# A change to a kernel

A Trainium2 kernel in Tile. Each change is traced through the code before it is run; then its result is given, and at the end why.

## The inputs

From the reference program:

~~~python
D_MODEL = 1024
BATCH = 1
SEQ = 1024
DEPTH = 1
DEC_BATCH = 1
DEC_SEQ = 1024
PAST_LEN = 128
ATT_HEADS = 8
HEAD_DIM = 64
ATT_WIDTH = ATT_HEADS * HEAD_DIM
SSM_WIDTH = D_MODEL - ATT_WIDTH
SSM_GROUP_CH = 16
SSM_GROUPS = SSM_WIDTH // SSM_GROUP_CH
SSM_STATE = 64
MIX_WIDTH = ATT_WIDTH + SSM_WIDTH
IN_COLS = 3 * ATT_WIDTH + SSM_WIDTH
D_FF = 4 * D_MODEL
PLE_DIM = 256
NUM_BUCKETS = 32
REL_MAX_DISTANCE = 1024
DIL_WINDOWS = (128, 512, 2048)
DIL_RATES = (1, 4, 16)
DT_MIN = 0.001
DT_MAX = 0.1
RMS_EPS = 1e-6
NEG_INF = -1e30
kernel_name = 'hybrid_s5_dilated_attention_encoder'
_first_inputs = setup_inputs
_narrow_inputs = setup_inputs
~~~

The reference program's inputs, by name, type and shape:

~~~text
x_prompt: float32 [1, 1024, 1024]
x_sample: float32 [1, 1024, 1024]
p_prompt: float32 [1, 1, 1024, 256]
p_sample: float32 [1, 1, 1024, 256]
rel_bias: float32 [32, 8]
g_mix: float32 [1, 1024]
w_in: float32 [1, 1024, 2048]
ssm_a_re: float32 [1, 2, 32, 64]
ssm_a_im: float32 [1, 2, 32, 64]
ssm_log_dt: float32 [1, 2, 32]
ssm_b_re: float32 [1, 2, 32, 64, 16]
ssm_b_im: float32 [1, 2, 32, 64, 16]
ssm_c_re: float32 [1, 2, 32, 16, 64]
ssm_c_im: float32 [1, 2, 32, 16, 64]
ssm_d: float32 [1, 32, 16]
w_glu: float32 [1, 512, 512]
b_glu: float32 [1, 512]
g_att_out: float32 [1, 512]
g_ssm_out: float32 [1, 512]
w_out: float32 [1, 1024, 1024]
g_mlp: float32 [1, 1024]
w_mlp1: float32 [1, 1024, 4096]
w_mlp2: float32 [1, 4096, 1024]
g_ple: float32 [1, 1024]
w_ple_gate: float32 [1, 1024, 1024]
w_ple_proj: float32 [1, 256, 1024]
g_final: float32 [1024]
~~~

## The kernel

This version passes the check below. Parts that the changes do not touch are left out, as marked.

~~~python
import math
from contextlib import ExitStack
import concourse.bass as bass
import concourse.tile as tile
from concourse import mybir
from concourse._compat import with_exitstack
from concourse.masks import make_identity
F32 = mybir.dt.float32
F32R = mybir.dt.float32r
BF16 = mybir.dt.bfloat16
I32 = mybir.dt.int32
AF = mybir.ActivationFunctionType
ALU = mybir.AluOpType
PSUM = bass.MemoryType.PSUM
P = 128
S = 1024
D = 1024
NG = 32
NCK = 128
# ... lines 20 to 39 left out
    eng.tensor_tensor(t1, a_re, b_re, op=ALU.mult)
    eng.tensor_tensor(t2, a_im, b_im, op=ALU.mult)
    eng.tensor_tensor(o_re, t1, t2, op=ALU.subtract)
    eng.tensor_tensor(t1, a_re, b_im, op=ALU.mult)
    eng.tensor_tensor(t2, a_im, b_re, op=ALU.mult)
    eng.tensor_tensor(o_im, t1, t2, op=ALU.add)
def ssm_params(nc, c, pool, ps, ident, a_re, a_im, log_dt, b_re, b_im, c_re, c_im, d, mask16):
    v = nc.vector
    W = NG
    def t(name, shape=None):
# ... lines 50 to 52 left out
    raw = t("p_raw", [2, P])
# ... lines 54 to 56 left out
    pst = ps.tile([P, 4, P], F32, tag="gp", name="p_ps")
    for i in range(2):
        nc.tensor.transpose(pst[:, i], raw[:, i], ident)
    are = t("p_are")
# ... lines 61 to 68 left out
    v.tensor_tensor(mag, are, dt, op=ALU.mult)
    exp_accurate(nc, pool, mag, mag, W)
    sg = t("p_sg", [1])
# ... lines 72 to 93 left out
    t1, t2 = t("p_t1", [4, W]), t("p_t2", [4, W])
# ... lines 95 to 110 left out
    v.tensor_tensor(x1, are, are, op=ALU.mult)
# ... lines 112 to 115 left out
    v.tensor_tensor(x1, am1, are, op=ALU.mult)
# ... lines 117 to 125 left out
    for src, pv, pwt in ((pw_re, pv_re, pwt_re), (pw_im, pv_im, pwt_im)):
# ... lines 127 to 137 left out
    w1, w2, w3 = t("p_w1", [W, 8]), t("p_w2", [W, 8]), t("p_w3", [W, 8])
    def b8(x):
        return x.unsqueeze(2).to_broadcast([P, W, 8])
    v.tensor_tensor(w1, pwt_re, b8(rot_re), op=ALU.mult)
    v.tensor_tensor(w2, pwt_im, b8(rot_im), op=ALU.mult)
    v.tensor_tensor(w3, w1, w2, op=ALU.subtract)
    v.tensor_tensor(w1, pwt_re, b8(rot_im), op=ALU.mult)
    v.tensor_tensor(w2, pwt_im, b8(rot_re), op=ALU.mult)
    v.tensor_tensor(pwt_im, w1, w2, op=ALU.add)
# ... lines 147 to 157 left out
class Ssm:
    def __init__(self, nc, tabs, pool, ps, pk, ident, b_re, b_im, c_re, c_im, d, mask16, u_scr, y_scr):
        self.nc, self.tabs, self.pool, self.ps, self.pk, self.ident = nc, tabs, pool, ps, pk, ident
        self.io = (b_re, b_im, c_re, c_im, d)
        self.mask16, self.u_scr, self.y_scr = mask16, u_scr, y_scr
        self.st = {}
    def t(self, name, shape, tag=None, bufs=1):
# ... lines 165 to 175 left out
    def inputs(self, b):
        nc, t, v, g0 = self.nc, self.t, self.nc.vector, 4 * b
        b_re, b_im = self.io[0:2]
        _, _, _, _, pwt_re, pwt_im, _, fre, fim = self.tabs
# ... lines 180 to 195 left out
        w1 = t("s_w1", [4, 8, 16], "s_a")
# ... lines 197 to 203 left out
    def head(self, b):
        nc, t, v, e, g0 = self.nc, self.t, self.nc.vector, self.nc.gpsimd, 4 * b
        rho = self.tabs[6]
        u, _, wt = self.st["in", b]
# ... lines 208 to 210 left out
            pw = self.ps.tile([P, 4, P], F32, tag="gp", name="s_pw")
# ... lines 212 to 214 left out
        r0 = t("s_r0", [8, NCK])
# ... lines 216 to 220 left out
        t1, t2 = t("s_t1", [4, 256]), t("s_t2", [4, 256])
        for g in range(0, 4, 2):
            for i, dst in enumerate((bre, bim)):
                pb = self.ps.tile([P, 2, 256], F32, tag="gp", name="s_pb")
# ... lines 225 to 230 left out
        v.tensor_tensor(q4(t2), q4(bim), S_, op=ALU.mult)
        v.tensor_tensor(t1, t1, t2, op=ALU.subtract)
        v.tensor_tensor(q4(t2), q4(bre), S_, op=ALU.mult)
        v.tensor_tensor(q4(bim), q4(bim), C_, op=ALU.mult)
        v.tensor_tensor(bim, bim, t2, op=ALU.add)
# ... lines 236 to 238 left out
        for src, dst in ((t1, bre), (bim, t2)):
# ... lines 240 to 255 left out
    def outputs(self, b):
        nc, t, v, g0 = self.nc, self.t, self.nc.vector, 4 * b
        ps, ident = self.pk, self.ident
        _, _, c_re, c_im, d = self.io
        _, _, pv_re, pv_im, _, _, _, _, _ = self.tabs
# ... lines 261 to 278 left out
        pre = pv_re[:, g0:g0 + 4].unsqueeze(3).to_broadcast(sh)
        pim = pv_im[:, g0:g0 + 4].unsqueeze(3).to_broadcast(sh)
        v.tensor_tensor(vre, cre, pre, op=ALU.mult)
# ... lines 282 to 284 left out
        v.tensor_tensor(v1, cim, pre, op=ALU.mult)
# ... lines 286 to 317 left out
    def back(self, b):
# ... lines 319 to 327 left out
        e.tensor_tensor(t1, t1, x, op=ALU.add)
        v.tensor_tensor(bim, bim, sre, op=ALU.subtract)
    def tail(self, b):
        nc, t, g0 = self.nc, self.t, 4 * b
        u = self.st["in", b][0]
        vre, vim, tt = self.st["out", b]
        _, bim, t1, _ = self.st["h", b]
        y = t("s_y", [4, 256], "s_t2")
        for g in range(0, 4, 2):
            py = self.ps.tile([P, 2, 256], F32, tag="gp", name="s_py")
# ... lines 338 to 359 left out
def rstd_newton(nc, ss, n_feat, shape, tags, names):
    v = nc.vector
    a, r, q = (pl.tile([P] + shape, F32, tag=tag, name=names + x) for (pl, tag), x in zip(tags, "arq"))
    v.tensor_scalar(a, ss, 1.0 / n_feat, 1e-6, op0=ALU.mult, op1=ALU.add)
    v.tensor_scalar(r.bitcast(I32), a.bitcast(I32), -0.5, 1597463007.0, op0=ALU.mult, op1=ALU.add)
    for _ in range(3):
        if shape == [1]:
# ... lines 367 to 370 left out
        v.tensor_scalar(q, q, -0.5, 1.5, op0=ALU.mult, op1=ALU.add)
        v.tensor_tensor(r, r, q, op=ALU.mult)
    return r
class Act:
    def __init__(self, pool, nk=8, tag="act", bufs=None):
        self.hi, self.lo = {}, {}
        for th in range(2):
            for kq in range(nk // 4):
                for d, n in ((self.hi, "h"), (self.lo, "l")):
                    d[kq, th] = pool.tile([P, 4, 512], F32R, tag=f"{tag}{th}", name=f"{tag}{n}{kq}{th}")
    def rhs(self, k, th):
        return self.hi[k // 4, th][:, k % 4], self.lo[k // 4, th][:, k % 4]
    def lhs(self, k, T):
        c = slice(P * (T % 4), P * (T % 4) + P)
        return self.hi[k // 4, T // 4][:, k % 4, c], self.lo[k // 4, T // 4][:, k % 4, c]
    def put(self, nc, kq, T, ps):
        c = slice(P * (T % 4), P * (T % 4) + P)
        hi, lo = self.hi[kq, T // 4][:, :, c], self.lo[kq, T // 4][:, :, c]
        nc.scalar.copy(hi, ps)
        return nc.vector.tensor_tensor(lo, ps, hi.bitcast(F32), op=ALU.subtract)
def mm3(nc, out, l, r, first, last):
    nc.tensor.matmul(out, l[0], r[0], start=first, stop=False)
    nc.tensor.matmul(out, l[0], r[1], start=False, stop=False)
    nc.tensor.matmul(out, l[1], r[0], start=False, stop=last)
class Weights:
    def __init__(self, nc, raw, pool, lo_eng):
        self.nc, self.raw, self.pool, self.lo_eng = nc, raw, pool, lo_eng
    def load(self, src, shape, eng=None):
        nc = self.nc
        eng = eng or self.lo_eng
        w = self.raw.tile([P] + shape, F32, tag="raw", name="wraw")
        hi = self.pool.tile([P] + shape, F32R, tag="wh", name="whi")
        lo = self.pool.tile([P] + shape, F32R, tag="wl", name="wlo")
        nc.sync.dma_start(out=w, in_=src)
        nc.scalar.copy(hi, w)
        eng.tensor_tensor(lo, w, hi.bitcast(F32), op=ALU.subtract)
        return hi, lo
    def cols(self, w, c0, nk=8, eng=None):
        return self.load(w[:, c0:c0 + P].rearrange("(k p) c -> p k c", p=P), [nk, P], eng)
    def rows(self, w, k0, c0, width=512):
        return self.load(w[P * k0:P * k0 + 2 * P, c0:c0 + width].rearrange("(k p) c -> p k c", p=P), [2, width])
def tok_rows(ap, T):
    return ap[P * T:P * T + P]
NL = 896
LOAD_AHEAD = 300
def bias_lines(nc, pool, ps, rel_bias, onehot, maskadd, lines):
    oh = pool.tile([P, NL], F32, name="oh")
    rb = pool.tile([P, P], F32, name="rb")
    ma = pool.tile([8, NL], F32, name="ma")
    ln = pool.tile([8, NL], F32, name="ln")
    nc.sync.dma_start(out=oh, in_=onehot)
    nc.sync.dma_start(out=ma, in_=maskadd)
    nc.vector.memset(rb, 0.0)
    nc.sync.dma_start(out=rb[0:32, 0:8], in_=rel_bias)
    for i in range(2):
        c = slice(448 * i, 448 * i + 448)
        pl = ps.tile([P, 448], F32, tag="gp", name="b_ps")
# ... lines 428 to 448 stand in the diff
            last = act.put(nc, kq, T0 + t, pt)
    return last
class PhaseA:
    def __init__(self, nc, tc, ctx, g_mix, w_in, ident, scr):
        self.nc, self.w_in, self.ident, self.scr = nc, w_in, ident, scr
        def pool(name, bufs, **k):
            return ctx.enter_context(tc.tile_pool(name=name, bufs=bufs, reuse_waits="tile", **k))
        self.wraw = pool("Ar", 4)
        self.one = pool("A", 1)
        self.actp = pool("Aa", 4)
        self.wp = pool("Aw", 5)
        self.zp = pool("Az", 3)
        self.sm = pool("As", 4)
        self.pt = pool("Ap", 2, space=PSUM)
        self.pg = pool("Ag", 3, space=PSUM)
        self.pk = pool("Ak", 1, space=PSUM)
        self.pp = pool("Agp", 2, space=PSUM)
        self.gbc = self.one.tile([P, D], F32, name="gmix")
        self.g_mix = g_mix
        self.last = None
        self.W = Weights(nc, self.wraw, self.wp, nc.vector)
    def norm(self, x, xp=None, groups=(4, 4), loads=(), mid=None):
        nc = self.nc
        act = Act(self.actp)
        T = 0
        for gi, n in enumerate(groups):
            if mid and gi == 1:
                mid()
            xts = []
            for t in range(n):
                xt = xp.tile([P, D], F32, tag="xt", name="xt") if xp else self.wraw.tile([P, D], F32, tag="raw", name="xt")
                nc.sync.dma_start(out=xt, in_=tok_rows(x, T + t))
# ... lines 481 to 487 stand in the diff
        return self.W.cols(self.w_in, 1536 + P * f, eng=eng)
    def fm(self, act, th, wb):
        o = self.pg.tile([P, 512], F32, tag="g", name="ag")
        for k in range(8):
            mm3(self.nc, o, (wb[0][:, k], wb[1][:, k]), act.rhs(k, th), k == 0, k == 7)
        return o
    def u(self, s, act, wbs):
        nc, scr = self.nc, self.scr
        for th in range(2):
            for f in range(4):
                o = self.fm(act, th, wbs[f])
                us = self.zp.tile([P, 8, 64], F32, tag="zh", name="us")
                nc.scalar.copy(us, o.rearrange("p (c s) -> p s c", s=8))
                for g in range(8):
                    nc.sync.dma_start(out=scr["u"][8 * f + g, :, :, s, 64 * th:64 * th + 64].rearrange("s h c -> h s c"),
                                      in_=us[16 * g:16 * g + 16])
    def wqk(self, pp):
        return [(nm, i, 2 * pp + k, self.W.cols(self.w_in, 512 * i + P * (2 * pp + k)))
                for k in range(2) for i, nm in enumerate(("zq", "zk"))]
    def qk(self, s, act, between, ws=None):
        nc, scr = self.nc, self.scr
        for pp in range(2):
            if pp or ws is None:
                ws = self.wqk(pp)
            for th in range(2):
                between(2 * pp + th)
                c = slice(512 * th, 512 * th + 512)
                for nm, i, p, wb in ws:
                    o = self.fm(act, th, wb)
                    hi = self.zp.tile([P, 512], F32R, tag="zh", name="zh")
                    lo = self.zp.tile([P, 512], F32R, tag="zl", name="zl")
                    sc = 0.125 if i == 0 else 1.0
                    nc.scalar.activation(hi, o, AF.Copy, scale=sc)
                    nc.vector.scalar_tensor_tensor(lo, o, sc, hi.bitcast(F32), op0=ALU.mult, op1=ALU.subtract)
                    nc.sync.dma_start(out=scr[nm, s, p][0][:, c], in_=hi.bitcast(F32))
                    nc.sync.dma_start(out=scr[nm, s, p][1][:, c], in_=lo.bitcast(F32))
    def v(self, s, act, between=None):
        nc, scr = self.nc, self.scr
        wbs = [self.W.rows(self.w_in, 2 * i, 1024) for i in range(4)]
        for T in range(8):
            if between and T == 4:
                between()
            o = self.pg.tile([P, 512], F32, tag="g", name="ag")
            for k in range(8):
                wb = wbs[k // 2]
                mm3(nc, o, act.lhs(k, T), (wb[0][:, k % 2], wb[1][:, k % 2]), k == 0, k == 7)
            hi = self.zp.tile([P, 512], F32R, tag="zh", name="vh")
            lo = self.zp.tile([P, 512], F32R, tag="zl", name="vl")
            nc.scalar.copy(hi, o)
            nc.vector.tensor_tensor(lo, o, hi.bitcast(F32), op=ALU.subtract)
            for i, t in enumerate((hi.bitcast(F32), lo.bitcast(F32))):
                dst = scr["zv", s][i]
                nc.sync.dma_start(out=dst[64 + P * T:64 + P * T + P], in_=t)
                if T == 0:
                    nc.sync.dma_start(out=dst[0:64], in_=t[0:64])
                if T == 7:
                    nc.sync.dma_start(out=dst[1088:1152], in_=t[64:128])
class PhaseB:
    def __init__(self, nc, tc, ctx, ident, scr):
        self.nc, self.tc, self.ident, self.scr = nc, tc, ident, scr
        def pool(name, bufs, **k):
            return ctx.enter_context(tc.tile_pool(name=name, bufs=bufs, reuse_waits="tile", **k))
        self.per = [pool("Bq0", 1)]
        self.bp = pool("Bb", 2)
        self.sp = pool("Bs", 3)
        self.ptp = pool("Bpt", 3)
        self.vp = pool("Bv", 2)
        self.op = pool("Bo", 1)
        self.ap = pool("Ba", 1)
        self.sm = pool("Bsm", 2)
        self.per.append(pool("Bq1", 1))
        self.ps_s = pool("Bps", 2, space=PSUM)
        self.ps_t = pool("Bpt2", 2, space=PSUM)
        self.ps_o = pool("Bpo", 2, space=PSUM)
        self.ps_x = pool("Bpx", 1, space=PSUM)
        self.ps_g = pool("Bpg", 1, space=PSUM)
    def pair(self, s, p, n):
        nc, scr, ident = self.nc, self.scr, self.ident
        v = nc.vector
        vc, v64, q, k = [], [], [], []
        with self.tc.high_priority(offset=LOAD_AHEAD):
            for h in range(2):
                t = self.per[n % 2].tile([P, S], F32R, tag=f"q{h}", name=f"q{h}")
                r = slice(64 * h, 64 * h + 64)
                for hl in range(2):
                    nc.sync.dma_start(out=t[64 * hl:64 * hl + 64].bitcast(F32), in_=scr["zq", s, p][hl, r])
                q.append(t)
                ks = []
                for hl in range(2):
                    t = self.per[n % 2].tile([P, S], F32R, tag=f"k{h}{hl}", name=f"k{h}{hl}")
                    for i in range(2):
                        nc.sync.dma_start(out=t[64 * i:64 * i + 64].bitcast(F32), in_=scr["zk", s, p][hl, r])
                    ks.append(t)
                k.append(ks)
            for hl in range(2):
                zv = scr["zv", s][hl][:, P * p:P * p + P]
                a = self.vp.tile([P, 4, 2, P], F32R, tag=f"vc{hl}", name=f"vc{hl}")
# ... lines 585 to 587 left out
                vc.append(a)
# ... lines 589 to 601 left out
        for blk in range(8):
            isA, b = blk < 4, blk % 4
            po = self.ps_o.tile([P, 2, 256], F32, tag="po", name="po")
            for h in range(2):
                pss = self.ps_s.tile([P, 2, 256], F32, tag="ps", name="pss")
# ... lines 607 to 630 left out
                pt = self.ps_t.tile([P, 4, P], F32, tag="pt", name="pt")
# ... lines 632 to 636 left out
                lo = self.ptp.tile([P, 4, P], F32R, tag="ptl", name="ptl")
# ... lines 638 to 640 left out
                if isA:
# ... lines 642 to 644 left out
                    for n_, (j, sl, oc) in enumerate(seq):
                        l = [vv[hl][:, j] for hl in range(2)]
                        r = [x[:, sl].rearrange("p a c -> p (a c)") for x in (hi, lo)]
                        mm3(nc, out[:, oc], l, r, n_ == 0, n_ == 2)
                else:
                    for kt in range(2):
                        l = [vc[hl][:, b, kt] for hl in range(2)]
                        r = [x[:, 2 * kt:2 * kt + 2].rearrange("p a c -> p (a c)") for x in (hi, lo)]
                        mm3(nc, out, l, r, kt == 0, kt == 1)
            for h in range(2):
                rows = slice(64 * h, 64 * h + 64)
                if isA:
                    nc.scalar.copy(ota[rows, 256 * b:256 * b + 256], po[rows, h])
                else:
                    nc.scalar.copy(otb[rows, b:S:4], po[rows, h])
        sd = scr["st", s, p]
        nc.sync.dma_start(out=sd, in_=stb.rearrange("p r k h f -> p (r k h f)"))
        sx = self.sm.tile([P, 4, 2, 2, 2], F32, tag="sx", name="sx")
# ... lines 663 to 666 left out
        m = self.sm.tile([P, 2, 8], F32, tag="m", name="m")
        ea = self.sm.tile([P, 2, 8], F32, tag="ea", name="ea")
        eb = self.sm.tile([P, 2, 8], F32, tag="eb", name="eb")
        dn = self.sm.tile([P, 2, 8], F32, tag="dn", name="dn")
        v.tensor_tensor(tk(m), tk(sta[:, 0]), sx[:, :, 0], op=ALU.min)
        v.tensor_tensor(ea, m, sta[:, 0], op=ALU.subtract)
        v.tensor_tensor(tk(eb), tk(m), sx[:, :, 0], op=ALU.subtract)
        nc.scalar.activation(ea, ea, AF.Exp)
        nc.scalar.activation(eb, eb, AF.Exp)
        v.tensor_tensor(dn, ea, sta[:, 1], op=ALU.mult)
        v.tensor_tensor(tk(m), tk(eb), sx[:, :, 1], op=ALU.mult)
        v.tensor_tensor(dn, dn, m, op=ALU.add)
        v.reciprocal(dn, dn)
        v.tensor_tensor(ea, ea, dn, op=ALU.mult)
        v.tensor_tensor(eb, eb, dn, op=ALU.mult)
        at = self.ap.tile([P, 8, 2, 64], F32, tag="at", name="at")
        tb = self.ap.tile([P, 4, 2, 64], F32, tag="tb", name="tb")
        for tq in range(2):
            for src, w, dst in ((ota, ea, at[:, 4 * tq:4 * tq + 4]), (otb, eb, tb)):
                px = self.ps_x.tile([P, 4, P], F32, tag="px", name="px")
                for i in range(4):
                    T = 4 * tq + i
                    nc.tensor.transpose(px[:, i], src[:, P * T:P * T + P], ident)
                ww = w[:, :, 4 * tq:4 * tq + 4].rearrange("p h t -> p t h").unsqueeze(3).to_broadcast([P, 4, 2, 64])
                v.tensor_tensor(dst, px.rearrange("p t (h e) -> p t h e", h=2), ww, op=ALU.mult)
            nc.gpsimd.tensor_tensor(at[:, 4 * tq:4 * tq + 4], at[:, 4 * tq:4 * tq + 4], tb, op=ALU.add)
        nc.sync.dma_start(out=scr["att", s][:, :, P * p:P * p + P].rearrange("t p e -> p t e"),
                          in_=at.rearrange("p t h e -> p t (h e)"))
class Glu:
    def __init__(self, nc, tc, ctx, io, ones, scr, ps):
        self.nc, self.io, self.ones, self.scr, self.ps = nc, io, ones, scr, ps
        def pool(name, bufs, **k):
            return ctx.enter_context(tc.tile_pool(name=name, bufs=bufs, reuse_waits="tile", side="right", **k))
        self.one = pool("G1", 1)
        self.two = pool("G2", 2)
        self.W = Weights(nc, self.two, self.two, nc.gpsimd)
        self.cols = self.one.tile([P, 8], F32, name="cols")
        nc.sync.dma_start(out=self.cols[:, 0:4], in_=io["b_glu"].rearrange("(f p) -> p f", p=P))
        nc.sync.dma_start(out=self.cols[:, 4:8], in_=io["g_ssm_out"].rearrange("(f p) -> p f", p=P))
        nc.vector.tensor_scalar(self.cols, self.cols, 0.5, None, op0=ALU.mult)
    def run(self, s):
        nc, io, scr, cols = self.nc, self.io, self.scr, self.cols
        v = nc.vector
        gt = []
        C0 = math.sqrt(2.0 / math.pi)
        for f in range(4):
            yt = self.two.tile([P, 8, NCK], F32, tag="yt", name="yt")
            nc.sync.dma_start(out=yt, in_=scr["y"][8 * f:8 * f + 8, :, :, s].rearrange("g h t c -> (g h) t c"))
            g_ = self.one.tile([P, S], F32, tag=f"g{f}", name=f"g{f}")
            z = yt.rearrange("p s c -> p (s c)")
            e = self.one.tile([P, S], F32, tag="ge", name="ge")
            nc.gpsimd.tensor_tensor(e, z, z, op=ALU.mult)
            nc.gpsimd.tensor_scalar(e, e, 8 * 0.044715 * C0, 2 * C0, op0=ALU.mult, op1=ALU.add)
            nc.gpsimd.tensor_tensor(e, e, z, op=ALU.mult)
            nc.scalar.activation(e, e, AF.Tanh)
            v.scalar_tensor_tensor(g_.rearrange("p (c s) -> p s c", s=8), e.rearrange("p (s c) -> p s c", s=8), 1.0, yt,
                                   op0=ALU.add, op1=ALU.mult)
            gt.append(g_)
        for th in range(2):
            c = slice(512 * th, 512 * th + 512)
            hi = self.one.tile([P, 4, 512], F32R, tag="ghi", name="ghi")
            lo = self.one.tile([P, 4, 512], F32R, tag="glo", name="glo")
            for f in range(4):
                nc.gpsimd.tensor_copy(hi[:, f], gt[f][:, c])
                nc.gpsimd.tensor_tensor(lo[:, f], gt[f][:, c], hi[:, f].bitcast(F32), op=ALU.subtract)
            sq = self.one.tile([P, 512], F32, tag="sq", name="sq")
            for f in range(4):
                wb = self.W.cols(io["w_glu"], P * f, 4)
                o = self.ps.tile([P, 512], F32, tag="gp", name="glu")
                for k in range(4):
                    mm3(nc, o, (wb[0][:, k], wb[1][:, k]), (hi[:, k], lo[:, k]), k == 0, k == 3)
                sg = self.two.tile([P, 512], F32, tag="sg", name="sg")
                nc.scalar.activation(sg, o, AF.Tanh, bias=cols[:, f:f + 1], scale=0.5)
                v.scalar_tensor_tensor(gt[f][:, c], sg, 1.0, gt[f][:, c], op0=ALU.add, op1=ALU.mult)
                if f == 0:
                    nc.gpsimd.tensor_tensor(sq, gt[f][:, c], gt[f][:, c], op=ALU.mult)
                else:
                    nc.gpsimd.tensor_tensor(sg, gt[f][:, c], gt[f][:, c], op=ALU.mult)
                    nc.gpsimd.tensor_tensor(sq, sq, sg, op=ALU.add)
            o = self.ps.tile([P, 512], F32, tag="gp", name="ssq")
            nc.tensor.matmul(o, self.ones, sq, start=True, stop=True)
            r = rstd_newton(nc, o, 2048, [512], [(self.one, "ra"), (self.one, "rr"), (self.one, "rq")], "g")
# ... lines 749 to 887 stand in the diff
    c = ctx.enter_context(tc.tile_pool(name="const", bufs=1))
    ident = c.tile([P, P], F32, name="ident")
    make_identity(nc, ident)
    ones = c.tile([P, P], F32, name="ones")
    nc.gpsimd.memset(ones, 1.0)
    m16 = c.tile([16, 16], F32, name="m16")
    scr = {"u": tc.dram_tile([NG, 8, 16, 2, NCK], F32, name="u_scr"),
           "y": tc.dram_tile([NG, 16, 8, 2, NCK], F32, name="y_scr"),
           "lines": tc.dram_tile([8, P, NL], F32, name="lines")}
    for s in range(2):
        scr["zv", s] = tc.dram_tile([2, 1152, 512], F32, name=f"zv{s}")
        scr["att", s] = tc.dram_tile([8, P, 512], F32, name=f"att{s}")
        scr["ssm", s] = tc.dram_tile([4, P, S], F32, name=f"ssm{s}")
        for p in range(4):
            scr["st", s, p] = tc.dram_tile([P, 32], F32, name=f"st{s}{p}")
            for nm in ("zq", "zk"):
                scr[nm, s, p] = tc.dram_tile([2, P, S], F32, name=f"{nm}{s}{p}")
    xs, ps_, ys = (io["x_prompt"], io["x_sample"]), (io["p_prompt"], io["p_sample"]), (y_prompt, y_sample)
    ssm_in = [io[n] for n in ("ssm_b_re", "ssm_b_im", "ssm_c_re", "ssm_c_im", "ssm_d")]
    with ExitStack() as ab:
        keep = ab.enter_context(tc.tile_pool(name="keep", bufs=1))
        right = ExitStack()
        with ExitStack() as as_:
            A = PhaseA(nc, tc, as_, io["g_mix"], io["w_in"], ident, scr)
            ps_gp = A.pp
            with tc.tile_pool(name="prep", bufs=1, side="right", reuse_waits="tile") as prep:
                with tc.tile_pool(name="x", bufs=8, side="right", reuse_waits="tile") as xp:
                    wbs = []
                    eng = nc.gpsimd
                    def first():
                        nc.sync.dma_start(out=A.gbc, in_=io["g_mix"].partition_broadcast(P))
                        wbs.append(A.wu(0, eng))
                    act = A.norm(xs[1], xp, (2, 2, 4), (first, lambda: wbs.append(A.wu(1, eng)),
                                                        lambda: wbs.extend((A.wu(2, eng), A.wu(3, eng)))))
                    after = A.last
                    A.u(1, act, wbs)
                    act = A.norm(xs[0], xp)
                    A.u(0, act, [A.wu(f, eng) for f in range(4)])
                nc.sync.dma_start(out=m16, in_=io["m16"])
                hold = ab.enter_context(ExitStack())
                hold.enter_context(tc.issue_after(after.ins if hasattr(after, "ins") else after))
                tabs = ssm_params(nc, keep, prep, ps_gp, ident, io["ssm_a_re"], io["ssm_a_im"], io["ssm_log_dt"],
                                  *ssm_in, m16)
                bias_lines(nc, prep, ps_gp, io["rel_bias"], io["onehot"], io["maskadd"], scr["lines"])
                hold.close()
            ssmp = right.enter_context(tc.tile_pool(name="ssm", bufs=1, side="right", reuse_waits="tile"))
            M = Ssm(nc, tabs, ssmp, ps_gp, A.pk, ident, *ssm_in, m16, scr["u"], scr["y"])
            M.step(0)
            A.v(0, act, lambda: M.step(1))
            A.qk(0, act, lambda p: M.step(2 + p) if p < 3 else None)
            ws = []
            act = A.norm(xs[1], mid=lambda: ws.extend(A.wqk(0)))
            A.qk(1, act, lambda p: M.step(5 + p) if p < 3 else None, ws)
            A.v(1, act)
        right.close()
        with ExitStack() as bs:
            B = PhaseB(nc, tc, bs, ident, scr)
            G = None
            for n in range(8):
                B.pair(n // 4, n % 4, n)
                if n in (4, 6):
                    if G is None:
                        gs = bs.enter_context(ExitStack())
                        G = Glu(nc, tc, gs, io, ones, scr, B.ps_g)
                    G.run((n - 4) // 2)
    with ExitStack() as cs:
        C = PhaseC(nc, tc, cs, io, ident, scr)
        for s in range(2):
            C.run(s, xs[s], ps_[s], ys[s])
_INS = ["x_prompt", "x_sample", "p_prompt", "p_sample", "rel_bias", "g_mix", "w_in", "ssm_a_re", "ssm_a_im",
        "ssm_log_dt", "ssm_b_re", "ssm_b_im", "ssm_c_re", "ssm_c_im", "ssm_d", "w_glu", "b_glu", "g_att_out",
        "g_ssm_out", "w_out", "g_mlp", "w_mlp1", "w_mlp2", "g_ple", "w_ple_gate", "w_ple_proj", "g_final"]
# ... lines 960 to 978 left out
def kernel(**inputs):
# ... lines 980 to 986 left out
    arrays, io = {}, {}
# ... lines 988 to 992 left out
        elif name not in ("rel_bias", "g_final", "onehot", "maskadd", "m16"):
            ap = ap[0]
        io[name] = ap
# ... lines 996 to 1000 left out
~~~

## The check

Each version is built for the chip and then run in the instruction-level simulator with its race detector on. The run must end, and the outputs must be finite and agree with the reference within bounds. A version can fail by a data race, a semaphore race, a deadlock, NaN or inf, wrong values, a read of memory that it has not written, or a refusal by the build. The simulator fills memory that was never written with NaN and refuses most reads of bytes that still belong to an earlier tile. Tile gives a tile its slot at its first write; tiles of one tag take their slots in the order in which the code first writes them, while other ready work may be reordered; a deadlock over slots is found when the kernel is built.

## Change 1, to the kernel above

~~~diff
--- before.py
+++ after.py
@@ -428,21 +428,19 @@
         nc.tensor.matmul(pl, rb, oh[:, c], start=True, stop=True)
         nc.vector.tensor_tensor(ln[:, c], pl[0:8], ma[:, c], op=ALU.add)
     nc.sync.dma_start(out=lines, in_=ln.unsqueeze(1).to_broadcast([8, P, NL]))
-def rstd_rows(nc, pools, srcs, n):
-    junk, small = pools
+def rstd_rows(nc, small, srcs, n, junks):
     m = len(srcs)
     ss = small.tile([P, m], F32, tag="ss", name="ss")
     for i, src in enumerate(srcs):
-        j = junk.tile([P, n], BF16, tag="junk", name="junk")
-        nc.scalar.activation(j, src, AF.Square, accum_out=ss[:, i:i + 1])
+        nc.scalar.activation(junks[i], src, AF.Square, accum_out=ss[:, i:i + 1])
     return rstd_newton(nc, ss, n, [m], [(small, "na"), (small, "nr"), (small, "nq")], "n")
-def norm_to_act(nc, pools, ps, ident, act, T0, srcs, dsts, gbc, nk=8):
-    r = rstd_rows(nc, pools, srcs, nk * P)
+def norm_to_act(nc, small, ps, tag, ident, act, T0, srcs, dsts, gbc, nk=8, junks=None):
+    r = rstd_rows(nc, small, srcs, nk * P, junks or dsts)
     last = None
     for t, (src, dst) in enumerate(zip(srcs, dsts)):
         nc.vector.scalar_tensor_tensor(dst, src, r[:, t:t + 1], gbc, op0=ALU.mult, op1=ALU.mult)
         for kq in range(nk // 4):
-            pt = ps.tile([P, 4, P], F32, tag="tp", name="n_ps")
+            pt = ps.tile([P, 4, P], F32, tag=tag, name="n_ps")
             for i in range(4):
                 k = 4 * kq + i
                 nc.tensor.transpose(pt[:, i], dst[:, P * k:P * k + P], ident)
@@ -481,7 +479,8 @@
                 xts.append(xt)
             if loads:
                 loads[gi]()
-            self.last = norm_to_act(nc, (self.one, self.sm), self.pt, self.ident, act, T, xts, xts, self.gbc)
+            junks = [self.one.tile([P, D], BF16, tag="junk", name="junk") for _ in range(n)]
+            self.last = norm_to_act(nc, self.sm, self.pt, "tp", self.ident, act, T, xts, xts, self.gbc, 8, junks)
             T += n
         return act
     def wu(self, f, eng=None):
@@ -749,139 +748,213 @@
             for f in range(4):
                 v.scalar_tensor_tensor(gt[f][:, c], gt[f][:, c], cols[:, 4 + f:5 + f], r, op0=ALU.mult, op1=ALU.mult)
                 nc.sync.dma_start(out=scr["ssm", s][f, :, c], in_=gt[f][:, c])
+class Blocks:
+    def __init__(self, pool):
+        self.b = {(i, j): pool.tile([P, 4, 512], F32, tag=f"act{i}", name=f"blk{i}{j}") for i in range(2) for j in range(2)}
+    def put(self, nc, kq, T, ps):
+        return nc.scalar.copy(self.b[T // 4, kq][:, :, P * (T % 4):P * (T % 4) + P], ps)
 class PhaseC:
     def __init__(self, nc, tc, ctx, io, ident, scr):
         self.nc, self.io, self.ident, self.scr = nc, io, ident, scr
         def pool(name, bufs, **k):
             return ctx.enter_context(tc.tile_pool(name="C" + name, bufs=bufs, reuse_waits="tile", **k))
-        self.raw = pool("raw", 4, side="right")
-        self.wp = pool("w", 6, side="right")
+        self.bp = pool("b", 1, side="right")
+        self.sp = pool("s", 2, side="right")
+        self.ops = pool("o", 3, side="right")
+        self.actp = pool("a", 4)
         self.hp = pool("h", 1)
-        self.actp = pool("a", 4)
-        self.hidp = pool("hid", 3)
-        self.scp = pool("sc", 2)
+        self.raw = pool("raw", 3)
+        self.wp = pool("w", 10)
         self.gp = pool("g", 1)
-        self.rp = pool("r", 2)
-        self.sm = pool("s", 4)
+        self.sm = pool("n", 4)
         self.pm1 = pool("p1", 3, space=PSUM)
-        self.pm2 = pool("p2", 3, space=PSUM)
-        self.pt = pool("pt", 2, space=PSUM)
-        self.W = Weights(nc, self.raw, self.wp, nc.gpsimd)
+        self.pm2 = pool("p2", 5, space=PSUM)
     def gvec(self, src, n):
         g = self.gp.tile([P, D], F32, tag="gbc", name="gbc")
         self.nc.sync.dma_start(out=g[:, 0:n], in_=src.partition_broadcast(P))
         return g[:, 0:n]
-    def norm(self, h, g):
+    def norm(self, h, g, a):
         gb = self.gvec(g, D)
-        a = Act(self.actp)
         for T in range(0, 8, 4):
-            fts = [self.scp.tile([P, D], F32, tag="sc", name="ft") for _ in range(4)]
-            norm_to_act(self.nc, (self.gp, self.sm), self.pt, self.ident, a, T, h[T:T + 4], fts, gb)
+            fts = [self.sp.tile([P, D], F32, tag="s", name="ft") for _ in range(4)]
+            junks = [self.raw.tile([P, D], BF16, tag="raw", name="junk") for _ in range(4)]
+            norm_to_act(self.nc, self.sm, self.pm1, "m1", self.ident, a, T, h[T:T + 4], fts, gb, 8, junks)
         return a
+    def split(self, pool, tag, src, shape, lo_eng):
+        hi = pool.tile([P] + shape, F32R, tag=tag[0], name="hi")
+        lo = pool.tile([P] + shape, F32R, tag=tag[1], name="lo")
+        self.nc.scalar.copy(hi, src)
+        lo_eng.tensor_tensor(lo, src, hi.bitcast(F32), op=ALU.subtract)
+        return hi, lo
+    def product(self, a, b):
+        nc = self.nc
+        banks = [self.pm2.tile([P, 512], F32, tag="m2", name="m2") for _ in range(4)]
+        nk = a.shape[1]
+        for k in range(nk):
+            ah, al = self.split(self.ops, ("ah", "al"), a[:, k], [512], nc.vector)
+            bh, bl = self.split(self.ops, ("bh", "bl"), b[k // 2][:, k % 2], [512], nc.gpsimd)
+            for t in range(4):
+                c = slice(P * t, P * t + P)
+                mm3(nc, banks[t], (ah[:, c], al[:, c]), (bh, bl), k == 0, k == nk - 1)
+        return banks
+    def strassen(self, A, s1, s2, B, t2, read):
+        nc = self.nc
+        v, g = nc.vector, nc.gpsimd
+        def each(out, x, y):
+            for o, p, q in zip(out, x, y):
+                g.tensor_tensor(o, p, q, op=ALU.subtract)
+        read(1, self.product(A[0, 0], B[0, 0]))
+        each(B[0, 0], B[0, 1], B[0, 0])
+        each(t2, B[1, 1], B[0, 0])
+        read(2, self.product(A[0, 1], B[1, 0]))
+        v.tensor_tensor(s1, A[1, 0], A[1, 1], op=ALU.add)
+        v.tensor_tensor(s2, s1, A[0, 0], op=ALU.subtract)
+        read(6, self.product(s2, t2))
+        read(5, self.product(s1, B[0, 0]))
+        v.tensor_tensor(A[0, 1], A[0, 1], s2, op=ALU.subtract)
+        each(B[0, 1], B[1, 1], B[0, 1])
+        read(3, self.product(A[0, 1], B[1, 1]))
+        v.tensor_tensor(A[1, 0], A[0, 0], A[1, 0], op=ALU.subtract)
+        each(B[1, 0], B[1, 0], t2)
+        read(7, self.product(A[1, 0], B[0, 1]))
+        read(4, self.product(A[1, 1], B[1, 0]))
+    def rows(self, w, tag, r0):
+        t = self.bp.tile([P, 2, D], F32, tag=tag, name=tag)
+        self.nc.sync.dma_start(out=t, in_=w[r0:r0 + 2 * P].rearrange("(k p) c -> p k c", p=P))
+        return [t[:, :, 512 * l:512 * l + 512] for l in range(2)]
+    def square_weights(self, w):
+        u = {(j, m): self.rows(w, ("b", "a")[m] + str(j), 512 * j + 256 * m) for m in range(2) for j in range(2)}
+        B = {(j, l): [u[j, m][l] for m in range(2)] for j in range(2) for l in range(2)}
+        t2 = [self.bp.tile([P, 2, 512], F32, tag="t2", name="t2"), self.sp.tile([P, 2, 512], F32, tag="s", name="t2b")]
+        return B, t2
+    def sums(self):
+        return [self.actp.tile([P, 4, 512], F32, tag="act1", name=f"s{i}") for i in range(2)]
+    def into_h(self, h, u2, new, last):
+        nc = self.nc
+        v = nc.vector
+        def add(T, l, x, eng):
+            o = h[T][:, 512 * l:512 * l + 512]
+            eng.tensor_tensor(o, o, x, op=ALU.add)
+        dst = {1: [(0, 0)], 2: [(0, 0)], 6: [], 5: [(0, 1), (4, 1)], 3: [(0, 1)], 7: [(4, 1), (4, 0)], 4: [(4, 0)]}
+        def read(i, banks):
+            for t in range(4):
+                if i == 1 and new:
+                    nc.scalar.copy(u2[:, t], banks[t])
+                elif i in (1, 6):
+                    v.tensor_tensor(u2[:, t], u2[:, t], banks[t], op=ALU.add)
+                for T0, l in dst[i]:
+                    add(T0 + t, l, banks[t], v)
+            if i == 6 and last:
+                for T0, l in ((4, 1), (0, 1), (4, 0)):
+                    for t in range(4):
+                        add(T0 + t, l, u2[:, t], nc.gpsimd)
+        return read
     def run(self, s, x, p, y):
-        nc, io, scr, W, ident = self.nc, self.io, self.scr, self.W, self.ident
+        nc, io, scr, ident = self.nc, self.io, self.scr, self.ident
         v = nc.vector
-        rp, hidp, pm1, pm2 = self.rp, self.hidp, self.pm1, self.pm2
-        mix = Act(self.actp)
+        pm1 = self.pm1
+        B, t2 = self.square_weights(io["w_out"])
+        mix = Blocks(self.actp)
         gatt = self.gvec(io["g_att_out"], 512)
-        for th in range(2):
-            c = slice(512 * th, 512 * th + 512)
-            for f in range(4):
-                st = rp.tile([P, 512], F32, tag="r", name="st")
-                nc.sync.dma_start(out=st, in_=scr["ssm", s][f, :, c])
-                hi, lo = mix.hi[1, th][:, f], mix.lo[1, th][:, f]
-                nc.scalar.copy(hi, st)
-                v.tensor_tensor(lo, st, hi.bitcast(F32), op=ALU.subtract)
-            for T in range(4 * th, 4 * th + 4, 2):
-                ats = [rp.tile([P, 512], F32, tag="r2", name="at") for _ in range(2)]
+        for i in range(2):
+            c = slice(512 * i, 512 * i + 512)
+            for T in range(4 * i, 4 * i + 4, 2):
+                ats = [self.raw.tile([P, 512], F32, tag="raw", name="at") for _ in range(2)]
+                ft = self.sp.tile([P, 2, 512], F32, tag="s", name="aft")
                 for t in range(2):
                     nc.sync.dma_start(out=ats[t], in_=scr["att", s][T + t])
-                norm_to_act(nc, (self.gp, self.sm), self.pt, ident, mix, T, ats, ats, gatt, 4)
+                norm_to_act(nc, self.sm, pm1, "m1", ident, mix, T, ats, [ft[:, 0], ft[:, 1]], gatt, 4)
+            nc.sync.dma_start(out=mix.b[i, 1], in_=scr["ssm", s][:, :, c].rearrange("f p c -> p f c"))
         h = []
         for T in range(8):
             ht = self.hp.tile([P, D], F32, tag=f"h{T}", name=f"h{T}")
             nc.sync.dma_start(out=ht, in_=tok_rows(x, T))
             h.append(ht)
-        for nb in range(2):
-            wbs = [W.rows(io["w_out"], 2 * i, 512 * nb) for i in range(4)]
-            c = slice(512 * nb, 512 * nb + 512)
-            for T in range(8):
-                o = pm2.tile([P, 512], F32, tag="m2", name="wo")
-                for k in range(8):
-                    wb = wbs[k // 2]
-                    mm3(nc, o, mix.lhs(k, T), (wb[0][:, k % 2], wb[1][:, k % 2]), k == 0, k == 7)
-                v.tensor_tensor(h[T][:, c], h[T][:, c], o, op=ALU.add)
-        fa = self.norm(h, io["g_mlp"])
-        for ch in range(16):
-            w1 = [W.cols(io["w_mlp1"], 256 * ch + P * i) for i in range(2)]
-            w2 = [W.rows(io["w_mlp2"], 2 * ch, 512 * i) for i in range(2)]
-            hid = []
-            for th in range(2):
-                hi = hidp.tile([P, 2, 512], F32R, tag="hh", name="hh")
-                lo = hidp.tile([P, 2, 512], F32R, tag="hl", name="hl")
-                for i in range(2):
+        u2 = self.hp.tile([P, 4, 512], F32, tag="u2", name="u2")
+        self.strassen(mix.b, *self.sums(), B, t2, self.into_h(h, u2, True, True))
+        fa = self.norm(h, io["g_mlp"], Act(self.actp))
+        u2 = self.hp.tile([P, 4, 512], F32, tag="u2", name="u2")
+        for ch in range(8):
+            hid = [self.bp.tile([P, 2, 2, 512], F32, tag=f"a{i}", name=f"hid{i}") for i in range(2)]
+            for blk in range(4):
+                ws = []
+                for kq in range(2):
+                    w = self.raw.tile([P, 4, P], F32, tag="raw", name="w1")
+                    nc.sync.dma_start(out=w, in_=io["w_mlp1"][512 * kq:512 * kq + 512, 512 * ch + P * blk:512 * ch + P * blk + P]
+                                      .rearrange("(k p) c -> p k c", p=P))
+                    ws.append(self.split(self.wp, ("w", "w"), w, [4, P], nc.gpsimd))
+                for th in range(2):
                     o = pm1.tile([P, 512], F32, tag="m1", name="m1")
                     for k in range(8):
-                        mm3(nc, o, (w1[i][0][:, k], w1[i][1][:, k]), fa.rhs(k, th), k == 0, k == 7)
-                    r = rp.tile([P, 512], F32, tag="r", name="r")
-                    nc.scalar.activation(r, o, AF.Relu)
-                    r2 = rp.tile([P, 512], F32, tag="r2", name="r2")
-                    nc.scalar.activation(r2, r, AF.Square)
-                    v.tensor_copy(hi[:, i], r2)
-                    v.tensor_tensor(lo[:, i], r2, hi[:, i].bitcast(F32), op=ALU.subtract)
-                hid.append((hi, lo))
-            for T in range(8):
-                hi, lo = hid[T // 4]
-                tc_ = slice(P * (T % 4), P * (T % 4) + P)
-                for nb in range(2):
-                    o = pm2.tile([P, 512], F32, tag="m2", name="m2")
-                    for k in range(2):
-                        mm3(nc, o, (hi[:, k, tc_], lo[:, k, tc_]), (w2[nb][0][:, k], w2[nb][1][:, k]), k == 0, k == 1)
-                    c = slice(512 * nb, 512 * nb + 512)
-                    v.tensor_tensor(h[T][:, c], h[T][:, c], o, op=ALU.add)
+                        hi, lo = ws[k // 4]
+                        mm3(nc, o, (hi[:, k % 4], lo[:, k % 4]), fa.rhs(k, th), k == 0, k == 7)
+                    z = hid[th][:, blk // 2, blk % 2]
+                    nc.scalar.activation(z, o, AF.Relu)
+                    nc.scalar.activation(z, z, AF.Square)
+            b = {}
+            for j in range(2):
+                for l, w in enumerate(self.rows(io["w_mlp2"], f"b{j}", 512 * ch + 256 * j)):
+                    b[j, l] = [w]
+            t2 = [self.bp.tile([P, 2, 512], F32, tag="t2", name="t2")]
+            s1, s2 = (self.sp.tile([P, 2, 512], F32, tag="s", name=f"s{i}") for i in range(2))
+            self.strassen({(i, j): hid[i][:, j] for i in range(2) for j in range(2)}, s1, s2, b, t2,
+                          self.into_h(h, u2, ch == 0, ch == 7))
         pa = {}
         for th in range(2):
-            hi = hidp.tile([P, 2, 512], F32R, tag="hh", name="ph")
-            lo = hidp.tile([P, 2, 512], F32R, tag="hl", name="pl")
-            pa[th] = (hi, lo)
             for tp in range(2):
-                pp = self.pt.tile([P, 2, 2, P], F32, tag="tp", name="pp")
+                pp = pm1.tile([P, 2, 2, P], F32, tag="m1", name="pp")
                 for t in range(2):
-                    T = 4 * th + 2 * tp + t
-                    pr = rp.tile([P, 256], F32, tag="r2", name="pr")
-                    nc.sync.dma_start(out=pr, in_=tok_rows(p, T))
+                    pr = self.raw.tile([P, 256], F32, tag="raw", name="pr")
+                    nc.sync.dma_start(out=pr, in_=tok_rows(p, 4 * th + 2 * tp + t))
                     for k in range(2):
                         nc.tensor.transpose(pp[:, k, t], pr[:, P * k:P * k + P], ident)
-                c = slice(256 * tp, 256 * tp + 256)
-                src = pp.rearrange("p k t c -> p k (t c)")
-                nc.scalar.copy(hi[:, :, c], src)
-                v.tensor_tensor(lo[:, :, c], src, hi[:, :, c].bitcast(F32), op=ALU.subtract)
-        ea = self.norm(h, io["g_ple"])
-        gf = None
-        for nb in range(2):
-            wg = [W.rows(io["w_ple_gate"], 2 * i, 512 * nb) for i in range(4)]
-            wpj = W.rows(io["w_ple_proj"], 0, 512 * nb)
-            c = slice(512 * nb, 512 * nb + 512)
-            for T in range(8):
-                tc_ = slice(P * (T % 4), P * (T % 4) + P)
-                o2 = pm2.tile([P, 512], F32, tag="m2", name="pj")
                 for k in range(2):
-                    mm3(nc, o2, (pa[T // 4][0][:, k, tc_], pa[T // 4][1][:, k, tc_]), (wpj[0][:, k], wpj[1][:, k]),
-                        k == 0, k == 1)
-                o = pm1.tile([P, 512], F32, tag="m1", name="gate")
-                for k in range(8):
-                    wb = wg[k // 2]
-                    mm3(nc, o, ea.lhs(k, T), (wb[0][:, k % 2], wb[1][:, k % 2]), k == 0, k == 7)
-                sg = rp.tile([P, 512], F32, tag="r", name="sg")
-                nc.scalar.activation(sg, o, AF.Sigmoid)
-                v.tensor_tensor(sg, sg, o2, op=ALU.mult)
-                v.tensor_tensor(h[T][:, c], h[T][:, c], sg, op=ALU.add)
-                if nb == 1:
-                    if gf is None:
-                        gf = self.gvec(io["g_final"], D)
-                    r = rstd_rows(nc, (self.gp, self.sm), [h[T]], D)
-                    v.scalar_tensor_tensor(h[T], h[T], r, gf, op0=ALU.mult, op1=ALU.mult)
-                    nc.sync.dma_start(out=tok_rows(y, T), in_=h[T])
+                    pa[th, tp, k] = self.split(self.wp, ("w", "w"), pp[:, k].rearrange("p t c -> p (t c)"), [256], v)
+        wph = self.actp.tile([P, 2, D], F32R, tag="act0", name="wph")
+        wpl = self.hp.tile([P, 2, D], F32R, tag="u2", name="wpl")
+        for k in range(2):
+            wr = self.sp.tile([P, D], F32, tag="s", name="wr")
+            nc.sync.dma_start(out=wr, in_=tok_rows(io["w_ple_proj"], k))
+            nc.scalar.copy(wph[:, k], wr)
+            nc.gpsimd.tensor_tensor(wpl[:, k], wr, wph[:, k].bitcast(F32), op=ALU.subtract)
+        B, t2 = self.square_weights(io["w_ple_gate"])
+        e = self.norm(h, io["g_ple"], Blocks(self.actp))
+        gf = self.gvec(io["g_final"], D)
+        g2 = self.actp.tile([P, 4, 512], F32, tag="act0", name="g2")
+        g22 = self.actp.tile([P, 4, 512], F32, tag="act0", name="g22")
+        done = {}
+        def gated(T, l, pre):
+            o2 = pm1.tile([P, 512], F32, tag="m1", name="pj")
+            tc_ = slice(P * (T % 2), P * (T % 2) + P)
+            c = slice(512 * l, 512 * l + 512)
+            for k in range(2):
+                hi, lo = pa[T // 4, T % 4 // 2, k]
+                mm3(nc, o2, (hi[:, tc_], lo[:, tc_]), (wph[:, k, c], wpl[:, k, c]), k == 0, k == 1)
+            sg = self.raw.tile([P, 512], F32, tag="raw", name="sg")
+            nc.scalar.activation(sg, pre, AF.Sigmoid)
+            v.tensor_tensor(sg, sg, o2, op=ALU.mult)
+            v.tensor_tensor(h[T][:, c], h[T][:, c], sg, op=ALU.add)
+            done[T] = done.get(T, 0) + 1
+            if done[T] == 2:
+                junk = self.raw.tile([P, D], BF16, tag="raw", name="junk")
+                r = rstd_rows(nc, self.sm, [h[T]], D, [junk])
+                v.scalar_tensor_tensor(h[T], h[T], r, gf, op0=ALU.mult, op1=ALU.mult)
+                nc.sync.dma_start(out=tok_rows(y, T), in_=h[T])
+        def read(i, banks):
+            for t in range(4):
+                if i == 1:
+                    nc.scalar.copy(g2[:, t], banks[t])
+                elif i == 6:
+                    v.tensor_tensor(g2[:, t], g2[:, t], banks[t], op=ALU.add)
+                elif i == 5:
+                    v.tensor_tensor(g22[:, t], g2[:, t], banks[t], op=ALU.add)
+                elif i == 7:
+                    v.tensor_tensor(g2[:, t], g2[:, t], banks[t], op=ALU.add)
+                if i in (2, 3, 7, 4):
+                    pre = self.raw.tile([P, 512], F32, tag="raw", name="pre")
+                    v.tensor_tensor(pre, (g2 if i in (2, 4) else g22)[:, t], banks[t], op=ALU.add)
+                    gated(t if i in (2, 3) else 4 + t, 0 if i in (2, 4) else 1, pre)
+        self.strassen(e.b, *self.sums(), B, t2, read)
 @with_exitstack
 def encoder_kernel(ctx, tc, io, y_prompt, y_sample):
     nc = tc.nc
~~~

### Trace

1. Hunks in order.
   - `rstd_rows` and `norm_to_act` take one small pool and a `junks` list, optional in `norm_to_act`, which also takes a PSUM tag.
   - `PhaseA.norm` makes n bf16 tiles of tag `junk` in `self.one` (1 slot).
   - `Blocks` holds four [P,4,512] F32 tiles, tags `act0`/`act1`.
   - `PhaseC.__init__` resizes the pools: PSUM is now `m1` 3 and `m2` 5.
   - New `split`, `product`, `strassen`, `rows`, `square_weights`, `sums`, `into_h`.
   - `run` is rewritten: mixing product, MLP in 8 chunks of 512, `pa`, `wph`/`wpl`, `gated`.

2. `junks or dsts`: in the attention case dsts are `ft[:, 0]`, `ft[:, 1]`. Square writes them, then `scalar_tensor_tensor` overwrites them from `ats`, which are separate `raw` tiles. With four junk tiles and 3 `raw` slots (1 in phase A), each tile is written once and never read, so it frees after its own write. Closed.

3. Is the seven-product algebra right? The order gives B00:=T1=B01-B00, t2=T2=B11-T1, S1=A10+A11, S2=S1-A00, A01:=A01-S2, B01:=B11-B01, A10:=A00-A10, B10:=B10-T2.
   - The outputs needed are C00=M1+M2, C01=M1+M6+M5+M3, C11=M1+M6+M7+M5, C10=M1+M6+M7+M4 (T4 carries the flipped sign, so plus).
   - `dst` adds 1,2 to (0,0); 5,3 to (0,1); 5,7 to (4,1); 7,4 to (4,0). `u2`=M1+M6 goes to the last three blocks.
   - No overwritten input is needed later under its old value: M2 reads A01 and B10 before they change, and M1 reads B00 first.
   The arithmetic agrees.

4. Does `u2` accumulate properly over chunks? ch=0, i=1 copies; ch=0, i=6 adds; ch=3 adds both; ch=7, i=6 adds and then gives `u2` to h through gpsimd, SBUF only. Products 5, 3, 7, 4 of ch=7 add later or around it, all in place on h tracked by Tile. Every value arrives once.

5. Indices.
   - Square case: `u[j,m]` starts at row 512j+256m, and product k uses `b[k//2][:, k%2]`, row 512j+128k.
   - `mix.b[i,0]` is attention and `mix.b[i,1]` is ssm, as before.
   - MLP: `z` sits at `[blk//2, blk%2]`, feature 512ch+128blk; the rows of B at 512ch+256j match it, nk=2. The last is ch=7, blk=3: 3584+384=3968, ending at 4096.
   - `pa[T//4, T%4//2, k]` with a column of 128*(T%2): T=5 gives pa[1,0], columns 128:256, which `pp[:, k, t]` filled with t=1.

6. `gated` inputs: i=2 uses g2=M1; i=3 uses g22=M1+M6+M5; i=7 uses g22 and adds M7 to g2; i=4 uses g2=M1+M6+M7. The calls reach (T,0) for i=2, (T,1) for i=3, (4+T,1) for i=7, (4+T,0) for i=4. `done[T]==2` comes after both halves. Correct.

7. Slots of tag `w`, 10: `pa` makes 8 splits, 16 tiles, all last read in `gated`. Is this a cycle? Tiles 1-10 cover pa[0,*,*] and pa[1,0,0]. Tile 11 waits for pa[0,0,*], last read by `gated(1,1)` in i=3. Calls before that use T 0..3 only, so tiles 1-8. Tiles 11-14 then take slots 1-4, and 15-16 take pa[0,1,0]'s after `gated(3,1)`. All of T≥4 comes in i=7 and i=4. No cycle through `w` itself.

8. What do the stalled splits hold? The third `pp` waits for its k=1 split and the fourth for both: two of the 3 `m1` slots. The norm's transposes and `o2` of `gated` each take one `m1` tile and release it, so the third slot serves them, as slots come from the free pool. `pr` tiles free after their transposes. Progress continues, narrowly.

9. Tag `act0`, 4 slots, at the gate product: `wph`, e.b[0,0], e.b[0,1], `g2`, then `g22` as a fifth at i=5. e.b[0,0] frees after product 1, S2 and S3 (`A[1, 0], A[0, 0], A[1, 0]`). S3 stands later in the code, but needs only A00, A10 and the finished S1 read, no bank and no g22. It is ready and may be moved ahead. Then g22 gets the slot, banks of product 5 drain, product 3 goes on. Tag `act1`: two blocks plus two sums, exactly 4.

10. Other single slots: `u2` passes from mix to MLP to `wpl`, each after the previous one's last adds. `a0`/`a1` pass from weights to `hid` and back, 8 KiB each. Tag `s` (2) goes aft, t2b, fts, s1/s2, wr, fts, t2b; each frees without the next. `m2`: four banks per product, 5 slots; the next product's later banks wait for reads that need nothing of that product. `gbc` is reloaded after its last reader.

11. Space in bytes per partition: b 4*8192+4096=36864; s 8192; o 12*2048=24576; a 8*8192=65536; h 32768+8192=40960; raw 6144; w 20480; g 4096. Sum 206848. Small tiles 16 at 32 B give 512, const about 1088: 208448. The Trainium skill's SBUF page gives about 208 KiB, 212992, usable. It fits by about 4.4 KiB. PSUM: 3+5=8 banks.

12. Legality: gpsimd operands (`each`, B's lo, the `w_mlp1` lo, `u2` adds, `wpl`) are all SBUF. `pa` splits read PSUM on vector. Each vector op has at most one PSUM input: `pre` (g2, bank), `sg` (sg, o2), h adds. Matmul operands are F32R made by copy and subtract; each output is one 2 KiB bank. The PSUM page clears written-bits bank-wide at a group's start; every open group has its own bank.

13. First-read check: `wph`, `wpl`, `g2`, `g22`, `t2`, sums and blocks are all written whole before reading. `gvec` returns only the loaded columns.

14. Weighing: no certain fault was found. The riskiest places are the 16 `pa` tiles on 10 slots and `g22` as fifth `act0` tile. They close by the order in which i=3 finishes T<4 before i=7 begins, and by S3 being independent of g22. A build deadlock stays the leading residual risk; the forecast is a pass.

Verdict before the run: it passes the check (chance of passing: 77 in 100).

### Result

The version passed the check.

## Why change 1 passed

A near version deadlocked:

~~~text
DeadlockException: Deadlock detected!
Tile h0_17074 (needed by I-17075, InstDMACopy from kernel.py::882) is waiting for a slot of tag 'h0' (without tag= or offset=, a tile's tag is its name) of pool 'Ch' (bufs=1); all of that tag's slots are held by h0_10014.
Tile h1_17076 (needed by I-17077, InstDMACopy from kernel.py::882) is waiting for a slot of tag 'h1' (without tag= or offset=, a tile's tag is its name) of pool 'Ch' (bufs=1); all of that tag's slots are held by h1_10016.
[cut]
~~~

From that version to this one (the hunks that bear on the fault; 7 others are left out):

~~~diff
--- before.py
+++ after.py
@@ -778,5 +778,6 @@
         for T in range(0, 8, 4):
             fts = [self.sp.tile([P, D], F32, tag="s", name="ft") for _ in range(4)]
-            norm_to_act(self.nc, self.sm, self.pm1, "m1", self.ident, a, T, h[T:T + 4], fts, gb)
+            junks = [self.raw.tile([P, D], BF16, tag="raw", name="junk") for _ in range(4)]
+            norm_to_act(self.nc, self.sm, self.pm1, "m1", self.ident, a, T, h[T:T + 4], fts, gb, 8, junks)
         return a
     def split(self, pool, tag, src, shape, lo_eng):
~~~

The tightest place is `PhaseC.norm`. It makes four `fts` tiles of tag `s` in `self.sp`, a pool of 2 slots. `rstd_rows` writes all four squares into `junks` before `rstd_newton` can give `r`, since `ss` needs all four columns.

In the passing version `junks` are `raw` tiles. Each is written once and never read, so four pass through 3 slots. Each `fts` tile is first written by `scalar_tensor_tensor`, after `r` exists. It is transposed and freed, so two slots suffice.

The near version passed no junks, so `junks or dsts` chose `fts`. Squares 0 and 1 took both slots. Those tiles still had to receive the normalised rows, which need `r`. `r` needed square 2, and square 2 needed a third slot: a certain cycle on any order. The deciding rule, a slot at first write held through the last access, comes from the check and the code.

The message shows `h0` and `h1` of a later `run` waiting for tiles still held. That fits a first `run` stuck at its norm, which all later uses of `h` follow. The printed part does not name tag `s`, so the link is likely, though the code alone forces the cycle. The attention call still uses `dsts`, but its two squares share one tile `ft`.

On a chip. No chip run of this version is shown, and a pass in the simulator leaves that open.

The trace in hindsight. The forecast was right. Step 2 decided it in part: it has each junk tile freed after its own write. Step 10 adds that tag `s` tiles free "without the next". Neither says that four `fts` share 2 slots and are safe only because the squares go elsewhere, before `r`. Step 14 ranks the `pa` tiles and `g22` as riskiest instead. The recount agrees: 206848 and 208448 bytes, 16 `pa` tiles on 10 slots, five `act0` tiles on 4. The pass settles the doubts about building: the `w` and `m1` slots in steps 7 and 8, the `g22` slot in step 9, and the space sum in step 11.

To carry over. When a scratch output is redirected into the destination tiles of a batch, count how many of those tiles are first written before the batch-wide result that lets the first one finish. That count must not exceed the slots of the tag.
